# A change to a kernel

A Trainium2 kernel in Tile. Each change is traced through the code before it is run; then its result is given, and at the end why.

## The inputs

From the reference program:

~~~python
D_MODEL = 1024
BATCH = 1
SEQ = 1024
DEPTH = 1
SSD_D_INNER = 1024
SSD_HEAD_DIM = 64
SSD_HEADS = SSD_D_INNER // SSD_HEAD_DIM
SSD_GROUPS = 2
SSD_D_STATE = 128
SSD_CONV = 4
SSD_CHUNK = 128
SSD_CONV_DIM = SSD_D_INNER + 2 * SSD_GROUPS * SSD_D_STATE
SSD_NORM_EPS = 1e-5
DA_HEADS = 8
DA_HEAD_DIM = 64
DA_WIDTH = DA_HEADS * 2 * DA_HEAD_DIM
ROPE_THETA = 500000.0
ROPE_DIM = DA_HEAD_DIM // 4
Q_BLOCK = 128
SUBLN_EPS = 1e-5
D_FF = 2816
FFN_CONV = 3
N_BRANCH = 2
NORM_EPS = 1e-6
IN_SPLITS = (
    SSD_D_INNER,
    SSD_D_INNER + SSD_CONV_DIM,
    SSD_D_INNER + SSD_CONV_DIM + SSD_HEADS,
    SSD_D_INNER + SSD_CONV_DIM + SSD_HEADS + DA_WIDTH,
    SSD_D_INNER + SSD_CONV_DIM + SSD_HEADS + 2 * DA_WIDTH,
    SSD_D_INNER + SSD_CONV_DIM + SSD_HEADS + 3 * DA_WIDTH,
)
IN_WIDTH = SSD_D_INNER + SSD_CONV_DIM + SSD_HEADS + 3 * DA_WIDTH + N_BRANCH * D_MODEL
kernel_name = 'hybrid_ssd_diffattn_gated_convffn'
~~~

The reference program's inputs, by name, type and shape:

~~~text
x: float32 [1, 1024, 1024]
c: float32 [1, 1024]
w_ada: float32 [1, 1024, 6144]
b_ada: float32 [1, 6144]
pre_norm1_w: float32 [1, 1024]
w_in: float32 [1, 1024, 7696]
conv_ssd_w: float32 [1, 4, 1536]
conv_ssd_b: float32 [1, 1536]
dt_bias: float32 [1, 16]
a_log: float32 [1, 16]
d_skip: float32 [1, 16]
ssd_norm_w: float32 [1, 1024]
w_ssd_o: float32 [1, 1024, 1024]
lambda_q1: float32 [1, 64]
lambda_k1: float32 [1, 64]
lambda_q2: float32 [1, 64]
lambda_k2: float32 [1, 64]
subln_w: float32 [1, 128]
w_attn_o: float32 [1, 1024, 1024]
w_out: float32 [1, 1024, 1024]
post_norm1_w: float32 [1, 1024]
pre_norm2_w: float32 [1, 1024]
w_up: float32 [1, 1024, 5632]
conv_ffn_w: float32 [1, 3, 5632]
conv_ffn_b: float32 [1, 5632]
w_down: float32 [1, 2816, 1024]
post_norm2_w: float32 [1, 1024]
~~~

## The kernel

This version passes the check below. Parts that the changes do not touch are left out, as marked.

~~~python
import math
from collections import deque
from contextlib import ExitStack
import numpy as np
import concourse.bass as bass
import concourse.tile as tile
from concourse import mybir
from concourse._compat import with_exitstack
F32 = mybir.dt.float32
F32R = mybir.dt.float32r
AF = mybir.ActivationFunctionType
ALU = mybir.AluOpType
AX = mybir.AxisListType
P = 128
D = 1024
S = 1024
HALF = 512
KD = D // P
NH = 16
# ... lines 20 to 22 left out
LAM_INIT = 0.8 - 0.6 * math.exp(-0.3 * 0)
NEG = -1.0e30
V_B1S, V_B1C, V_PN1, V_CW, V_CB, V_SUB, V_FW, V_FB = 0, 8, 16, 24, 72, 84, 85, 217
# ... lines 26 to 32 stand in the diff
        self.free_list = list(range(n))
        self.of = {}
    def get(self, name, dtype=F32, shape=(P, D)):
        k = self.free_list.pop(0)
        t = self.pool.tile(list(shape), dtype, tag=f"s{k}", name=name, bufs=1)
        self.of[id(t)] = (k, t)
        return t
# ... lines 40 to 45 left out
    def put(self, *tiles):
# ... lines 47 to 64 stand in the diff
        return pmm.tile([P, 2, HALF], F32, tag="mm", name=name, bufs=2)
    def ps_wa(name):
        return pp.tile([P, HALF], F32, tag="wa", name=name, bufs=2)
    def ps_wb(name):
        return pp.tile([P, HALF], F32, tag="wb", name=name, bufs=1)
    def ps_wc(name):
        return pp.tile([P, HALF], F32, tag="wc", name=name, bufs=1)
    def split(hi, lo, raw):
        A.activation(hi, raw, AF.Copy)
        V.tensor_tensor(lo, raw, hi.bitcast(F32), op=ALU.subtract)
    def load_block(ap, name):
        raw = wp.tile([P, KD, P], F32, tag="wraw", name=f"{name}_raw", bufs=3)
        SP.dma_start(raw.rearrange("p k c -> p (k c)"), ap)
        hi = wp.tile([P, KD, P], F32R, tag="whi", name=f"{name}_hi", bufs=4)
        lo = wp.tile([P, KD, P], F32R, tag="wlo", name=f"{name}_lo", bufs=4)
        split(hi, lo, raw)
        return hi, lo
    def load_moving(src, k0, nk, c0, w, name):
        raw = wp.tile([P, nk, w], F32, tag="wraw", name=f"{name}_raw", bufs=3)
        SP.dma_start(raw, src[k0 * P : (k0 + nk) * P, c0 : c0 + w].rearrange("(k p) c -> p k c", p=P))
        hi = wp.tile([P, nk, w], F32R, tag="whi", name=f"{name}_hi", bufs=4)
        lo = wp.tile([P, nk, w], F32R, tag="wlo", name=f"{name}_lo", bufs=4)
# ... lines 87 to 90 left out
        for i, ((lh, ll), (rh, rl)) in enumerate(pairs):
# ... lines 92 to 98 left out
    def dump(name, ap):
        if dbg is not None and name in dbg:
            SP.dma_start(dbg[name], ap)
    xts = [SL.get(f"xt{i}") for i in range(8)]
# ... lines 103 to 117 stand in the diff
        G.tensor_tensor(dst, dst, nhalf[:, : dst.shape[-1]], op=ALU.pow)
    scl = const("scl", [P, KD])
    A.activation(scl, cT, AF.Silu)
    hT = [[new_hl(f"hT{k}_{h}") for h in range(2)] for k in range(KD)]
    ss1 = const("ss1", [P, 8])
    rs1 = const("rs1", [P, 8])
    diag = SL.get("diag", F32, (P, 8, P))
    crow = SL.get("crow")
    adat = [[SL.get(f"ada{s}{n}") for n in "ac"] for s in range(3)]
    rrow = SL.get("rrow", F32, (P, 2, HALF))
    raw3 = SL.get("wf3_raw", F32, (P, KD, P))
    KH = KD // 2
# ... lines 130 to 142 left out
        A.activation(junk_a, xts[i], AF.Square, accum_out=ss1[:, i : i + 1])
    def dot(out, in0, in1, junk, first=0.0):
        V.tensor_tensor_reduce(out=junk, in0=in0, in1=in1, scale=1.0, scalar=first, op0=ALU.mult, op1=ALU.add, accum_out=out)
# ... lines 146 to 170 left out
    def high_h(k, half, src=None):
        xh, hi = xh_of(k, half), hT[k][half][:, 0, :]
# ... lines 173 to 181 left out
    raw0 = [wp.tile([P, KD, P], F32, tag="wraw", name=f"wf{b}_raw", bufs=3) for b in range(3)] + [raw3]
    w0 = [[wp.tile([P, KD, P], F32R, tag=f"w{n}", name=f"wf{b}_{n}", bufs=4) for n in ("hi", "lo")] for b in range(NF)]
# ... lines 184 to 194 left out
    def products(k, half, blocks=range(NF)):
# ... lines 196 to 203 left out
        for _ in range(n):
# ... lines 205 to 207 left out
        gw[j] = wp.tile([P, KD, P], F32, tag="wraw", name=f"wgs{j}_raw", bufs=3)
        SP.dma_start(gw[j].rearrange("p k c -> p (k c)"), a["w_gate"][j])
    def gate_split(j, own=False):
# ... lines 211 to 213 left out
            hi, lo = [wp.tile([P, KD, P], F32R, tag=f"w{n}", name=f"wgs{j}_{n}", bufs=4) for n in ("hi", "lo")]
# ... lines 215 to 217 left out
    def pair_sum(n, k):
# ... lines 219 to 225 left out
        else:
            V.scalar_tensor_tensor(part(r21, k), part(r21, k), col(k + KH), part(r22, k), op0=ALU.add, op1=ALU.subtract)
    order = (("b11", "X"), ("b21", "Z"), ("t2", "X"), ("t1", "Y"), ("t3", "X"), ("b22", "Y"), ("t4", "X"))
    pairs = [("gs", 4, 5), ("rope", 0, 0), ("gs", 6, 7), ("rope", 1, 1), ("gs", 8, 9), ("qk", 2, 2), ("gs", 10, 11)]
    pairs += [("qk", 3, 3), ("gs", 12, 13), ("gs", 14, 15)] + [("xbc", b, b + 1) for b in range(2, 12, 2)]
    HX = {"b11": [hT[k][0] for k in range(KH)], "b21": [hT[k + KH][0] for k in range(KH)], "b22": [hT[k + KH][1] for k in range(KH)]}
# ... lines 232 to 239 stand in the diff
    gsd = [dp.tile([P, S], F32, tag=f"gsd{j}", name=f"gsd{j}") for j in range(8)]
    gad = [dp.tile([P, S], F32, tag=f"gad{j}", name=f"gad{j}") for j in range(8)]
    msd = [dp.tile([P, S], F32, tag=f"msd{j}", name=f"msd{j}") for j in range(8)]
    atd = [dp.tile([P, S], F32, tag=f"atd{j}", name=f"atd{j}") for j in range(8)]
    x1d = [dp.tile([P, D], F32, tag=f"x1d{i}", name=f"x1d{i}") for i in range(8)]
# ... lines 245 to 251 stand in the diff
    kld = dp.tile([2, 64, 8, S], F32, tag="kld", name="kld")
    acd = dp.tile([1, 8, NH, P], F32, tag="acd", name="acd")
    rowd = [dp.tile([1, D], F32, tag=f"rowd{i}", name=f"rowd{i}") for i in range(2)]
    xcd = dp.tile([P, 8, KD, P], F32, tag="xcd", name="xcd")
    h12d = [dp.tile([P, S], F32, tag=f"h12d{k}", name=f"h12d{k}") for k in range(KH)]
    def store_qk(kind, b, hi, lo, tok=slice(0, S)):
        hi, lo = [t if t is None else t.bitcast(F32) for t in (hi, lo)]
# ... lines 259 to 265 left out
        while r < P:
            m, d0 = divmod((b - 2) * P + r, 48)
            n = min(48 - d0, P - r)
            pieces.append((m, 16 + d0, r, n))
            r += n
        for m, d0, r, n in pieces:
            for src, dst, dd in ((hi, qd, 0), (lo, qd, 64)) if kind == "w_q" else ((hi, khd, 0), (lo, kld, 0)):
                SP.dma_start(dst[m // 8, dd + d0 : dd + d0 + n, m % 8, tok], src[r : r + n, :])
    def gate_out(ps, half, dst, vev):
# ... lines 275 to 298 stand in the diff
    def x_load():
# ... lines 300 to 303 left out
        src = {"gs": ("w_gate", "w_gate"), "xbc": ("w_xbc", "w_xbc"), "qk": ("w_q", "w_k"), "rope": ("w_q", "w_k")}[kind]["fv".index(n)]
        t = xw[n, m] = wp.tile([P, 2, KH, P], F32, tag="wraw", name=f"xw{n}{m}", bufs=3)
# ... lines 306 to 316 left out
        t = xhl[m, p] = wp.tile([P, 2, KH, P], F32R, tag=("whi", "wlo")[i % 2], name=f"xw{m}_{order[p][0]}", bufs=4)
# ... lines 318 to 322 left out
        (a11, a12), (a21, a22) = [[xw[n, m][:, h] for h in range(2)] for n in "fv"]
        (s2, s1), (s3, s4) = [[t[:, h] for h in range(2)] for t in sab]
        o, x_, y_, op = ((s1, a21, a22, ALU.add), (s2, s1, a11, ALU.subtract), (s3, a11, a21, ALU.subtract), (s4, a12, s2, ALU.subtract))[i]
        V.tensor_tensor(o, x_, y_, op=op)
# ... lines 327 to 333 left out
        n, bk = order[p]
        o, t = xbank[m][bk], xhl[m, p]
        first = p in (0, 1, 3)
# ... lines 337 to 342 left out
    n_ada, n_ald = 0, 0
    adac = const("adac", [P, 4 * KD])
    gcol = const("gcol", [P, 2 * KD])
# ... lines 346 to 356 left out
        src = ada_of.pop(n_ada)
# ... lines 358 to 421 left out
    def gate_half(j, half):
        ps = ps_wa(f"gs{j}_{half}")
        block_half(ps, gw[j], hT, half)
        return ps
    def hi_of(n, k, src):
# ... lines 427 to 460 stand in the diff
        load_x(3)
# ... lines 462 to 548 left out
        for n, (k, half) in enumerate(units):
# ... lines 550 to 583 left out
            if n == 6:
                for j in range(KH):
# ... lines 586 to 594 stand in the diff
        cgv = [None, [SL.get(f"xc{n}1") for n in "gv"]]
        pair_sum("t2", 3)
        pg = gate_half(2, 0)
        gate_out(pg0[1], 1, gsd[0], vev)
        hi_of("t2", 3, r22)
        lo_of("t2", 1, r22)
# ... lines 601 to 605 left out
        for half in range(2):
# ... lines 607 to 647 left out
        evs_x = [SL.get(f"xevs{i}", F32, (P, 2, HALF)) for i in range(2)]
        SL.put(*b12)
        cgv[0] = [SL.get(f"xc{n}0") for n in "gv"]
# ... lines 651 to 654 left out
        def ps_x(i, name):
            return pmx.tile([P, HALF], F32, tag=f"x{i}", name=name, bufs=1)
        for m, (kind, *_) in enumerate(pairs):
# ... lines 658 to 663 left out
            for p in range(7):
# ... lines 665 to 692 left out
                    V.tensor_tensor(cv[:, HALF:], bank["X"], ev_[:, 0, :], op=ALU.add)
# ... lines 694 to 696 left out
                    V.tensor_tensor(cg[:, HALF:], bank["Y"], ev_[:, 1, :], op=ALU.add)
# ... lines 698 to 705 left out
                if p in ada_at.get(m, ()):
# ... lines 707 to 709 left out
                    if m == 1 and p == 6:
                        SL.put(*adas)
                        rop.extend(SL.get(n) for n in ("ropc", "rops"))
# ... lines 713 to 727 stand in the diff
                        z_split(0)
                    elif p == 5:
                        z_sum(0, 0)
# ... lines 731 to 747 stand in the diff
        t0 = f(sp0_)
        t1 = sp1_
        x_ = f(dtr)
        A.activation(aexp, rows[:, R_AL : R_AL + NH], AF.Exp)
        V.scalar_tensor_tensor(t0, x_, -1.0, x_, op0=ALU.mult, op1=ALU.min)
# ... lines 753 to 755 left out
        V.tensor_scalar(t1, t0, 2.0, None, op0=ALU.add)
# ... lines 757 to 759 left out
        V.tensor_tensor(t0, t0, t1, op=ALU.mult)
        yield
        V.tensor_tensor(t1, t0, t0, op=ALU.mult)
# ... lines 763 to 771 left out
        V.tensor_tensor(dtf, dtf, t0, op=ALU.mult)
        yield
        V.scalar_tensor_tensor(dtf, x_, 0.0, dtf, op0=ALU.max, op1=ALU.add)
        yield
# ... lines 776 to 782 stand in the diff
        A.activation(f(ea), f(acum), AF.Exp)
        A.activation(f(cd), pa[:, CH : 2 * CH], AF.Exp)
        V.tensor_tensor(f(dte), pa[:, CH : 2 * CH], f(acum), op=ALU.subtract)
        A.activation(f(dte), f(dte), AF.Exp)
# ... lines 787 to 793 stand in the diff
        SP.dma_start(acd[0].rearrange("c h l -> h c l"), at_[:NH, :].rearrange("h (c l) -> h c l", l=P))
        SL.put(at_)
    RH = NH // 2
    def load_decay(u):
        if u < 16:
            c, g = divmod(u, 2)
# ... lines 800 to 806 stand in the diff
        if own is not None:
            hi, lo = own
        else:
            hi = wp.tile([P, 2, HALF], F32R, tag="whi", name=f"wv{vh}_{kp}_hi", bufs=4)
            lo = wp.tile([P, 2, HALF], F32R, tag="wlo", name=f"wv{vh}_{kp}_lo", bufs=4)
        wv[vh, kp] = hi, lo
# ... lines 813 to 818 left out
    dec = None
    def ada_end():
        vcol = lambda v0: vec[:, v0 : v0 + KD]
        V.scalar_tensor_tensor(a2c, a2c, 1.0, vcol(V_PN2), op0=ALU.add, op1=ALU.mult)
# ... lines 823 to 871 stand in the diff
        for _ in range(n):
            next(dec, None)
# ... lines 874 to 876 left out
    def new_b12(ks):
        for k in ks:
# ... lines 879 to 884 stand in the diff
        z_split(3)
# ... lines 886 to 892 stand in the diff
        ada_end()
        z_mms(0, 2)
        z_keep(0, "X", 1)
# ... lines 896 to 899 left out
        z_load("a11", 1)
        z_load("a21", 1)
        z_mms(0, 3)
        z_keep(0, "Y", 0)
        z_split(6)
        z_load("a12", 1)
# ... lines 906 to 984 stand in the diff
    BT, CT = [xbcT[8], xbcT[9]], [xbcT[10], xbcT[11]]
# ... lines 986 to 994 left out
    ssy = const("ssy", [P, 8, 2])
# ... lines 996 to 1002 left out
        for _ in range(min(n, len(bg))):
# ... lines 1004 to 1010 left out
        for vh in range(2):
# ... lines 1012 to 1042 left out
        was[n] = wp.tile([P, 4, QW], F32, tag="wraw", name=f"was{n}", bufs=3)
# ... lines 1044 to 1049 left out
        a11, a21, a22, a12 = (t[:, i, :] for i in range(4))
        V.tensor_tensor(a22, a21, a22, op=ALU.add)
        V.tensor_tensor(a21, a11, a21, op=ALU.subtract)
        V.tensor_tensor(a11, a22, a11, op=ALU.subtract)
        V.tensor_tensor(a12, a12, a11, op=ALU.subtract)
# ... lines 1055 to 1064 left out
    def fill(n):
        for _ in range(n):
            next(stream, None)
# ... lines 1068 to 1110 left out
        py = ps_wb(f"py{c}_{g}")
# ... lines 1112 to 1172 left out
            raws[n] = wp.tile([P, KD, P], F32, tag="wraw", name=f"{kind}{j}_raw", bufs=3)
            SP.dma_start(raws[n].rearrange("p k c -> p (k c)"), a[kind][j])
    def split_later(n):
# ... lines 1176 to 1178 left out
        raw = raws.pop(n)
        hi = wp.tile([P, KD, P], F32R, tag="whi", name=f"{kind}{j}_hi", bufs=4)
        lo = wp.tile([P, KD, P], F32R, tag="wlo", name=f"{kind}{j}_lo", bufs=4)
# ... lines 1182 to 1197 left out
    with tc.manual_schedule(engines={EN.PE, EN.DVE, EN.Activation, EN.SP}):
        chunk_in(0)
        fill(2)
# ... lines 1201 to 1210 stand in the diff
        V.tensor_tensor(nlam, lams[:, 1:2], lams[:, 0:1], op=ALU.subtract)
        V.tensor_scalar(nlam, nlam, -LAM_INIT, None, op0=ALU.add)
        subw = const("subw", [P, 1])
        V.tensor_scalar(subw, vec[:, V_SUB : V_SUB + 1], 1.0 - LAM_INIT, None, op0=ALU.mult)
        load_z(0)
        fill(6)
        for u in range(16):
            nxt = u + 1 < 16
# ... lines 1219 to 1268 left out
    vt = [SL.take(t, f"vt{i}", F32, (P, 8, P)) for i, t in enumerate((M[1], yt[2]))]
    thl = [[SL.get(f"tq{n}{i}", F32R) for n in ("hi", "lo")] for i in range(2)]
    pt_ = [[SL.get(f"p{b}_{s}") for s in range(2)] for b in range(2)]
    mw = SL.get("mw")
    ssum = const("ssum", [P, 2, 2])
    nmx = const("nmx", [P, 2, 2])
# ... lines 1275 to 1280 stand in the diff
            V.scalar_tensor_tensor(lo, ps, qscale[kind], hi.bitcast(F32), op0=ALU.mult, op1=ALU.subtract)
            store_qk(kind, b, hi, lo, slice(half * HALF, (half + 1) * HALF))
            finished.add(("low", kind, b, half))
        lows.append(f_)
# ... lines 1285 to 1293 left out
    def load_yT(k, half):
        SL.put(hT[k][half])
        yT[k][half] = new_hl(f"yT{k}_{half}")
        SP.dma_start(yT[k][half].bitcast(F32), ytd[:, 2 * k : 2 * k + 2, half * HALF : (half + 1) * HALF])
# ... lines 1298 to 1305 left out
    def dense_stream():
        for i, (n, half) in enumerate(units):
# ... lines 1308 to 1323 left out
            for k in range(KD):
# ... lines 1325 to 1327 left out
                T.matmul(ps, w[1][:, k, :], xh_, start=False, stop=(k == KD - 1))
# ... lines 1329 to 1336 stand in the diff
                gated(j, half, ps)
# ... lines 1338 to 1359 left out
    def fill(n):
        for _ in range(n):
            next(stream, None)
    items = [(j, i) for j in range(8) for i in range(8)]
    def masked_min(sc, L, col):
        V.tensor_tensor_reduce(out=sc, in0=sc, in1=mw[:, S - L :], scale=1.0, scalar=3.0e38, op0=ALU.add, op1=ALU.min, accum_out=col)
    def scores(t, behind=None):
        j, i = items[t]
        emitted["scores"] += 1
        qs_, ks_, kl = qst[j % 2], kst[j % 2], klo[j % 2]
# ... lines 1370 to 1377 stand in the diff
            sc = ps_mm(f"sc{j}_{i}")
            for s in range(2):
                mms(sc[:, s, :], s)
            if behind is not None:
                behind()
# ... lines 1383 to 1389 stand in the diff
            behind()
        for s in range(2):
            sc = scs[s]
            masked_min(sc[:, :L], L, nmx[:, bq, s : s + 1])
            if s == 0:
                A.activation(pr[s][:, :L], sc[:, :L], AF.Exp, scale=-1.0, bias=nmx[:, bq, s : s + 1], accum_out=ssum[:, bq, s : s + 1])
        return sc
    def probs(t, sc, n_bg):
        i = items[t][1]
        L, bq = (i + 1) * P, i % 2
        pr = pt_[bq]
# ... lines 1401 to 1412 left out
        for n0 in range(0, L, HALF):
            ksl = slice(n0, min(L, n0 + HALF))
            V.scalar_tensor_tensor(pr[0][:, ksl], pr[1][:, ksl], coef[:, bq : bq + 1], pr[0][:, ksl], op0=ALU.mult, op1=ALU.add)
    def transposes(t, k0):
        j, i = items[t]
        nk = min(4, i + 1 - k0)
# ... lines 1419 to 1425 left out
    def values(t, k0, at, nk):
        j, i = items[t]
        grp, qi = divmod(i, 4)
# ... lines 1429 to 1433 left out
    def norm_o(j, grp):
        po, r0 = po_of[j, grp], rsm[:, grp, :, 0]
        A.copy(ob, po)
        def first():
            V.tensor_tensor(sqt, r0, r0, op=ALU.mult)
            V.tensor_tensor(sqt, sqt, sso, op=ALU.mult)
# ... lines 1440 to 1446 stand in the diff
        bg.extendleft([(("norm", j, grp), second), (None, lambda: None), (None, lambda: None), (None, first), (None, lambda: None), (None, squares)])
    def out_o(j, grp):
        need(("norm", j, grp))
        ptr = ps_wb(f"ot{j}_{grp}")
        for qi in range(4):
            T.transpose(ptr[:, qi * P : (qi + 1) * P], ob[:, qi, :], ident)
# ... lines 1453 to 1455 left out
        A.activation(oe, ptr, AF.Copy, scale=subw)
# ... lines 1457 to 1466 left out
    def a_sum(n, k):
        x_, y_ = [quarter(q, k) for q in minus[n]]
        V.tensor_tensor(quarter(homes[n], k), x_, y_, op=ALU.subtract)
# ... lines 1470 to 1484 left out
        for _ in range(min(n, len(prep))):
# ... lines 1486 to 1494 left out
        t = aw[kind, m] = wp.tile([P, 2, KH, P], F32, tag="wraw", name=f"wao{kind}{m}", bufs=3)
# ... lines 1496 to 1514 left out
        t = ahl[m, p] = wp.tile([P, 2, KH, P], F32R, tag=("whi", "wlo")[n_ahl % 2], name=f"wao{m}_{order[p][0]}", bufs=4)
        n_ahl += 1
        split(t[:, 0], t[:, 1], a_left(m, p))
    def a_mms(m, p, ks=range(KH)):
        n, bk = order[p]
        o, t = abank[m][bk], ahl[m, p]
        first = p in (0, 1, 3)
# ... lines 1522 to 1528 left out
    def gate_in(m, half=0):
# ... lines 1530 to 1533 left out
    def gate_c(j, half, src=None):
# ... lines 1535 to 1550 left out
    with tc.manual_schedule(engines={EN.PE, EN.DVE, EN.Activation, EN.Pool}):
        for n in range(NFIRST - 6):
            fill(1)
            if n == 1:
# ... lines 1555 to 1561 stand in the diff
                turn_y(7, 1, ps_wc)
# ... lines 1563 to 1565 left out
        osb = SL.get("osb", F32, (P, 2, 4, P))
        ob, oe = osb[:, 0], osb[:, 1].rearrange("p q d -> p (q d)")
# ... lines 1568 to 1570 left out
        fill(6)
        pend = None
        for t, (j, i) in enumerate(items):
            quota = (j * sum(share) + sum(share[: i + 1])) * nfill // (8 * sum(share)) - done
            done += quota
# ... lines 1576 to 1601 stand in the diff
                SL.put(*qst[0], *kst[0], *klo[0], vt[0])
                for r in range(2):
                    r_get(r, 0)
# ... lines 1605 to 1611 stand in the diff
                pend = (j, i // 4)
            elif i % 4 == 2:
                pend = None
        SL.put(*pt_[0], *qst[1], *kst[1], *klo[1], *pt_[1], vt[1], *aTs, mw)
# ... lines 1616 to 1697 left out
            V.tensor_tensor(mraw[2 * m + 1][:, H1], abank[m]["X"], evq(m, 0), op=ALU.add)
# ... lines 1699 to 1708 left out
            V.tensor_tensor(mraw[2 * m][:, H1], abank[m]["Y"], evq(m, 1), op=ALU.add)
# ... lines 1710 to 1719 left out
            raw = wp.tile([P, 2, HALF], F32, tag="wraw", name=f"wo1_{kp}_raw", bufs=3)
# ... lines 1721 to 1760 left out
                    V.tensor_tensor(mv[:, H1], bank["X"], evq(m, 0), op=ALU.add)
                    aw_split(m + 1, 1)
                else:
                    V.tensor_tensor(mg[:, H1], bank["Y"], evq(m, 1), op=ALU.add)
# ... lines 1765 to 1802 left out
        a11, a12, a21, a22 = ra[:, 0], ra[:, 1], rb[:, 0], rb[:, 1]
        V.tensor_tensor(a22, a21, a22, op=ALU.add)
        V.tensor_tensor(a21, a11, a21, op=ALU.subtract)
        V.tensor_tensor(a11, a22, a11, op=ALU.subtract)
        V.tensor_tensor(a12, a12, a11, op=ALU.subtract)
        for i, (x_, y_) in enumerate(((a11, a22), (a21, a12))):
# ... lines 1809 to 1814 left out
    order = (("b11", "X"), ("b21", "Z"), ("t2", "X"), ("t1", "Y"), ("t3", "X"), ("b22", "Y"), ("t4", "X"))
# ... lines 1816 to 1823 left out
        for _ in range(n):
# ... lines 1825 to 1828 left out
            t = wt[kind, m] = wp.tile([P, 2, KH, P], F32, tag="wraw", name=f"wu{kind}{m}", bufs=3)
# ... lines 1830 to 1855 left out
            t = wp.tile([P, 2, KH, P], F32R, tag=("whi", "wlo")[i % 2], name=name, bufs=4)
# ... lines 1857 to 1867 left out
        (a11, a12), (a21, a22) = [[wt[n, m][:, h] for h in range(2)] for n in "fv"]
# ... lines 1869 to 1988 left out
    with tc.manual_schedule(engines={EN.PE, EN.DVE, EN.Activation, EN.Pool}):
# ... lines 1990 to 2198 left out
        def left_part(p, kp):
# ... lines 2200 to 2202 left out
            nk = min(2, KF - 2 * kp)
# ... lines 2204 to 2209 left out
            src = gld[n] if n[0] == "a" else gld["s12" if n in ("s1", "s2") else "s34"][:, :, 1 - int(n[1]) % 2, :]
            SP.dma_start(st[:, :nk], src[:, 2 * kp : 2 * kp + nk, :])
            split(hi[:, :nk], lo[:, :nk], st[:, :nk])
        def right_part(p, kp):
            n = downs[p][1]
            nk = min(2, KF - 2 * kp)
            if n[0] == "b":
# ... lines 2217 to 2225 stand in the diff
            return hi, lo
        def down_mms(p, kp, q):
            rn, bk = downs[p][1:]
            more = rn in ("t2", "t3", "t4", "b22")
            o = dbank[bk][q]
# ... lines 2231 to 2238 left out
        wd = {}
# ... lines 2240 to 2382 left out
def host_arrays(i):
# ... lines 2384 to 2389 left out
    z, xbc, dtc, q, k, v, gates = np.split(w_in, [1024, 2560, 2576, 3600, 4624, 5648], axis=1)
# ... lines 2391 to 2398 left out
    rows = np.concatenate([f("dt_bias"), f("a_log"), f("d_skip"), f("lambda_q1"), f("lambda_k1"), f("lambda_q2"), f("lambda_k2")])[None]
# ... lines 2400 to 2405 left out
    return {
        "x": np.ascontiguousarray(i["x"])[0],
        "cT": np.ascontiguousarray(np.ascontiguousarray(i["c"])[0].reshape(8, 128).T),
        "w_ada": np.ascontiguousarray(f("w_ada")[:, 2048:].reshape(1024, 4, 8, 128).transpose(1, 2, 3, 0)),
        "w_ada1": np.ascontiguousarray(f("w_ada")[:, :2048].reshape(1024, 2, 8, 128).transpose(2, 1, 3, 0)),
        "xT": np.ascontiguousarray(np.ascontiguousarray(i["x"])[0].T).reshape(8, 128, 1024),
        "vec": np.ascontiguousarray(vec),
# ... lines 2413 to 2419 stand in the diff
        "w_gate": blocks(gates),
# ... lines 2421 to 2442 left out
~~~

## The check

Each version is built for the chip and then run in the instruction-level simulator with its race detector on. The run must end, and the outputs must be finite and agree with the reference within bounds. A version can fail by a data race, a semaphore race, a deadlock, NaN or inf, wrong values, a read of memory that it has not written, or a refusal by the build. The simulator fills memory that was never written with NaN and refuses most reads of bytes that still belong to an earlier tile. Tile gives a tile its slot at its first write; tiles of one tag take their slots in the order in which the code first writes them, while other ready work may be reordered; a deadlock over slots is found when the kernel is built. The race detector takes semaphore waits and drains, with what follows from them, as order. Queue order serves between TensorE's matmuls and transposes, except in the row-tile case below; on another engine it does not order a compute instruction's write after an earlier compute instruction's read, whatever the distance. It also counts as data races, when nothing orders them, two engines on one PSUM bank and 32-partition quadrant, reads included; two matmuls from different row tiles of one tiling mode into one bank and quadrant; and two Pool instructions in which different Q7 cores both read or both write the same 16 partitions, the cores being counted from each operand's start partition. A wait on an engine's compute instruction covers its earlier compute instructions. Most reads of SBUF or PSUM bytes last written under another tensor's name are refused, padding included.

## Change 1, to the kernel above

~~~diff
--- before.py
+++ after.py
@@ -26,7 +26,7 @@
 V_BA, V_PN2, V_PO1, V_PO2 = 261, 293, 301, 309
 NVEC = 317
 R_DTB, R_AL, R_DS, R_LAM = 0, 16, 32, 48
-NROW = 48 + 256
+NROW = 48
 class Slots:
     def __init__(self, pool, n):
         self.pool = pool
@@ -47,18 +47,27 @@
         for t in tiles:
             k, _ = self.of.pop(id(t))
             self.free_list.append(k)
+class Ring:
+    def __init__(self, pool):
+        self.pool = pool
+    def tile(self, shape, dtype, **kw):
+        n = math.prod(shape[1:])
+        t = self.pool.tile([P, D + 64], dtype, **kw)[:, :n]
+        return t.rearrange("p (a b) -> p a b", b=shape[2]) if len(shape) == 3 else t.rearrange("p (a b c) -> p a b c", b=shape[2], c=shape[3])
 @with_exitstack
 def kernel_body(ctx: ExitStack, tc: tile.TileContext, a: dict, out: bass.AP, dbg=None):
     nc = tc.nc
     V, A, G, T, SP = nc.vector, nc.scalar, nc.gpsimd, nc.tensor, nc.sync
+    cq = ctx.enter_context(tc.tile_pool(name="cq", bufs=1))
+    wp = Ring(ctx.enter_context(tc.tile_pool(name="wp", bufs=1)))
+    sp = ctx.enter_context(tc.tile_pool(name="sp", bufs=1))
     cp = ctx.enter_context(tc.tile_pool(name="cp", bufs=1))
-    wp = ctx.enter_context(tc.tile_pool(name="wp", bufs=1))
-    sp = ctx.enter_context(tc.tile_pool(name="sp", bufs=1))
     pp = ctx.enter_context(tc.tile_pool(name="pp", bufs=1, space=bass.MemoryType.PSUM))
     dp = ctx.enter_context(tc.tile_pool(name="dp", bufs=1, space=bass.MemoryType.DRAM))
     SL = Slots(sp, NSLOT)
     def const(name, shape, dtype=F32):
-        return cp.tile(shape, dtype, tag=name, name=name)
+        pool = cq if name in ("cT", "nhalf", "aexp", "ident", "adac", "gcol", "ssy") else cp
+        return pool.tile(shape, dtype, tag=name, name=name)
     pairs_of_banks = ExitStack()
     pmm = pairs_of_banks.enter_context(tc.tile_pool(name="pmm", bufs=1, space=bass.MemoryType.PSUM))
     def ps_mm(name):
@@ -103,15 +112,16 @@
     def load_x(i):
         SP.dma_start(xts[i], a["x"][i * P : (i + 1) * P, :])
     cT = const("cT", [P, KD])
+    nhalf = const("nhalf", [P, 8])
+    aexp = const("aexp", [P, NH])
+    ident = const("ident", [P, P])
+    ones = const("ones", [P, P])
     SP.dma_start(cT, a["cT"])
     load_x(0)
-    ident = const("ident", [P, P])
     SP.dma_start(ident, a["ident"])
     load_x(1)
     vec = const("vec", [P, NVEC])
-    ones = const("ones", [P, P])
     V.memset(ones, 1.0)
-    nhalf = const("nhalf", [P, 8])
     V.memset(nhalf, -0.5)
     def rstd_of(dst, ss, mean_scale, eps):
         V.tensor_scalar(dst, ss, mean_scale, eps, op0=ALU.mult, op1=ALU.add)
@@ -232,8 +242,6 @@
     b12 = [hT[k][1] for k in range(KH)]
     qscale = {"w_q": -0.125, "w_k": 1.0}
     rows = const("rows", [P, NROW])
-    tri = const("tri", [P, P])
-    maskbig = const("maskbig", [P, P])
     zdh = [dp.tile([P, 4, D], F32, tag=f"zd{h}", name=f"zd{h}") for h in range(2)]
     vd = [dp.tile([P, D], F32, tag=f"vd{i}", name=f"vd{i}") for i in range(8)]
     ytd = dp.tile([P, 2 * KD, S], F32, tag="ytd", name="ytd")
@@ -245,7 +253,7 @@
     KF = NFF // 2
     gld = {n: dp.tile([P, KF, HALF], F32, tag=f"gld_{n}", name=f"gld_{n}") for n in ("a11", "a12", "a22")}
     gld |= {n: dp.tile([P, KF, 2, HALF], F32, tag=f"gld_{n}", name=f"gld_{n}") for n in ("s12", "s34")}
-    wtd = [dp.tile([P, KF, 2, HALF], F32, tag=f"wtd_{i}", name=f"wtd_{i}") for i in range(2)]
+    wtd = [dp.tile([P, KF, HALF], F32, tag="wtd_0", name="wtd_0"), dp.tile([P, KF, 2, HALF], F32, tag="wtd_1", name="wtd_1")]
     wsa = [[dp.tile([P, 2, HALF], F32, tag=f"wsa{m}_{i}", name=f"wsa{m}_{i}") for i in range(2)] for m in range(4)]
     qd = dp.tile([2, P, 8, S], F32, tag="qd", name="qd")
     khd = dp.tile([2, 64, 8, S], F32, tag="khd", name="khd")
@@ -275,24 +283,40 @@
         e = vev[:, half, :]
         A.activation(e, ps, AF.Tanh, scale=0.5)
         SP.dma_start(dst[:, half * HALF : (half + 1) * HALF], e)
-    ZW = (D + NH) // 4
+    ZW = (264, 256)
     zleft, zop = {}, {}
     def z_load(n, g):
-        kh, h = int(n[2]) - 1, int(n[1]) - 1
-        c0 = 2 * ZW * h + ZW * g
-        t = zxr.rearrange("p (k c) -> p k c", c=ZW) if n == "a22" else wp.tile([P, KH, ZW], F32, tag="wraw", name=f"wz{n}{g}", bufs=3)
-        SP.dma_start(t, a["w_zdt"][kh * HALF : (kh + 1) * HALF, c0 : c0 + ZW].rearrange("(k p) c -> p k c", p=P))
+        kh, h, w = int(n[2]) - 1, int(n[1]) - 1, ZW[g]
+        c0 = 2 * ZW[0] * g + w * h
+        src = a["w_zdt"][kh * HALF : (kh + 1) * HALF, c0 : c0 + w].rearrange("(k p) c -> p k c", p=P)
+        if n == "a22":
+            t = [z22[i][:, :, :w] for i in range(2)]
+            for i in range(2):
+                SP.dma_start(t[i], src[:, 2 * i : 2 * i + 2, :])
+        else:
+            whole = wp.tile([P, KH, w], F32, tag="wraw", name=f"wz{n}{g}", bufs=3)
+            SP.dma_start(whole, src)
+            t = [whole]
         zleft[n, g] = t
     def z_sum(i, g):
         a11, a12, a21, a22 = (zleft[n, g] for n in ("a11", "a12", "a21", "a22"))
         o, x_, y_, op = ((a21, a21, a22, ALU.add), (a11, a21, a11, ALU.subtract), (a21, a22, a11, ALU.subtract), (a12, a12, a11, ALU.subtract))[i]
-        V.tensor_tensor(o, x_, y_, op=op)
+        if i % 2:
+            V.tensor_tensor(o[0], x_[0], y_[0], op=op)
+            return
+        for h in range(2):
+            ks = slice(2 * h, 2 * h + 2)
+            piece = lambda t: t[h] if len(t) == 2 else t[0][:, ks]
+            V.tensor_tensor(piece(o), piece(x_), piece(y_), op=op)
     def z_split(i):
         g, p = divmod(i, 7)
-        n = order[p][0]
-        hi = wp.tile([P, KH, ZW], F32R, tag="whi", name=f"wz{g}{n}_hi", bufs=4)
-        lo = wp.tile([P, KH, ZW], F32R, tag="wlo", name=f"wz{g}{n}_lo", bufs=4)
-        split(hi, lo, zleft[("a11", "a12", "a11", "a21", "a21", "a12", "a22")[p], g])
+        n, w = order[p][0], ZW[g]
+        hi = wp.tile([P, KH, w], F32R, tag="whi", name=f"wz{g}{n}_hi", bufs=4)
+        lo = wp.tile([P, KH, w], F32R, tag="wlo", name=f"wz{g}{n}_lo", bufs=4)
+        src = zleft[("a11", "a12", "a11", "a21", "a21", "a12", "a22")[p], g]
+        for h, t in enumerate(src):
+            ks = slice(KH // len(src) * h, KH // len(src) * (h + 1))
+            split(hi[:, ks], lo[:, ks], t)
         zop[i] = hi, lo
     xw, xhl, xbank = {}, {}, {}
     x_loads = [(n, m) for m in range(len(pairs)) for n in "fv"]
@@ -427,34 +451,33 @@
         A.activation(HX[n][k][:, 0, :], part(src, k), AF.Copy)
     def lo_of(n, k, src):
         V.tensor_tensor(HX[n][k][:, 1, :], part(src, k), HX[n][k][:, 0, :].bitcast(F32), op=ALU.subtract)
-    wdr = []
-    wset = lambda k: wdr[1] if k == 9 else wdr[0]
+    wdr = [None] * 2
+    dn_set = {0: 0, 1: 0} | {k: k % 2 for k in range(2, 7)} | {7: 0, 8: 0, 9: 1, 10: 0}
+    def new_wdr(i, name):
+        wdr[i] = [SL.get(f"{name}{j}", F32, (P, 2, HALF)) for j in range(2)]
     def down_load(k, i):
         r0 = (k + KF * i) * P
-        SP.dma_start(wset(k)[i].rearrange("p h c -> p (h c)"), a["w_down"][r0 : r0 + P, :])
-    def down_sum(k, i):
-        (b11, b12), (b21, b22) = [(t[:, 0, :], t[:, 1, :]) for t in wset(k)]
-        o, x_, y_ = ((b11, b12, b11), (b12, b22, b12), (b22, b22, b11), (b21, b21, b22))[i]
-        V.tensor_tensor(o, x_, y_, op=ALU.subtract)
-        if i % 2 == 1:
-            SP.dma_start(wtd[i // 2][:, k, :, :], wset(k)[i // 2])
-    n_dn, n_dl = 0, 0
-    dn_loads = [(k, i) for k in (0, 1, 2, 3, 4, 5, 6, 7, 8, 10) for i in range(2)]
+        SP.dma_start(wdr[dn_set[k]][i].rearrange("p h c -> p (h c)"), a["w_down"][r0 : r0 + P, :])
+    n_dn = 0
     def down(what):
-        nonlocal n_dn, n_dl
+        nonlocal n_dn
         for x_ in what:
-            if x_ == "s":
-                down_sum(*divmod(n_dn, 4))
-                n_dn += 1
-            else:
-                down_load(*dn_loads[n_dl])
-                n_dl += 1
-    down_at = {(2, 4): "l", (2, 6): "l", (3, 2): "s", (3, 3): "s", (3, 4): "s", (3, 5): "l", (3, 6): "s", (4, 0): "l", (4, 1): "s", (4, 2): "s", (4, 3): "s"}
-    down_at |= {(4, 4): "ls", (4, 5): "l", (4, 6): "s", (5, 0): "s", (5, 2): "s", (5, 4): "s"}
-    down_at |= {(9, 4): "l", (9, 5): "l", (10, 2): "s", (10, 3): "s", (10, 4): "s", (10, 5): "ls", (10, 6): "l"}
-    for m in (11, 12, 13):
-        down_at |= {(m, 1): "s", (m, 2): "s", (m, 3): "s", (m, 4): "ls", (m, 5): "l"}
-    down_at |= {(14, 1): "s", (14, 2): "s"}
+            if isinstance(x_, tuple):
+                down_load(*x_)
+                continue
+            k, i = divmod(n_dn, 3)
+            n_dn += 1
+            (b11, b12), (b21, b22) = [(t[:, 0, :], t[:, 1, :]) for t in wdr[dn_set[k]]]
+            o, x_, y_ = ((b11, b12, b11), (b22, b22, b11), (b21, b21, b22))[i]
+            V.tensor_tensor(o, x_, y_, op=ALU.subtract)
+            if i == 0:
+                SP.dma_start(wtd[0][:, k], b11)
+            elif i == 2:
+                SP.dma_start(wtd[1][:, k], wdr[dn_set[k]][1])
+    down_at = {(2, 4): [(0, 0)], (2, 6): [(0, 1)], (3, 2): "s", (3, 3): "s", (3, 4): "s", (3, 5): [(1, 0)], (4, 0): [(1, 1)], (4, 2): "s", (4, 4): "s", (4, 6): "s"}
+    down_at |= {(9, 4): [(2, 0)], (9, 5): [(2, 1)], (10, 3): ["s", (3, 0)], (10, 4): ["s", (3, 1)], (10, 6): ["s", (4, 0)]}
+    for m in range(11, 15):
+        down_at |= {(m, 0): ["s"] + [(m - 7, 1)] * (m > 10 and m < 14), (m, 3): "s", (m, 6): ["s"] + [(m - 6, 0)] * (m < 13)}
     EN = mybir.EngineType
     with tc.manual_schedule(engines={EN.PE, EN.DVE, EN.Activation, EN.SP}):
         load_x(2)
@@ -586,9 +609,7 @@
                     SP.dma_start(h12d[j], b12[j].rearrange("p h t -> p (h t)").bitcast(F32))
             if n == 9:
                 x_load()
-        SP.dma_start(rows, a["rows"].broadcast_to([P, NROW]))
-        SP.dma_start(tri, a["tri"])
-        SP.dma_start(maskbig, a["maskbig"])
+        SP.dma_start(rows, a["rows"][:, :NROW].broadcast_to([P, NROW]))
         x_load()
         SL.put(diag, *[t for p_ in adat for t in p_], rrow, raw3, *xT.values())
         vev1 = SL.get("vev1", F32, (P, 2, HALF))
@@ -713,15 +734,15 @@
                         swt.extend(SL.get(f"sw{n}") for n in range(2))
                         SP.dma_start(rop[0], a["ropc"])
                         SP.dma_start(rop[1], a["rops"])
-                if (m, p) in ((2, 4), (9, 4)):
-                    wdr[:] = [[SL.get(f"wdr0{j}", F32, (P, 2, HALF)) for j in range(2)]]
+                if (m, p) in ((2, 4), (9, 4), (10, 3)):
+                    new_wdr(int(m == 10), f"wdr{m}")
                 down(down_at.get((m, p), ""))
-                if (m, p) == (5, 6):
-                    SL.put(*wdr[0])
+                if (m, p) in ((5, 1), (14, 2)):
+                    SL.put(*wdr[int(m == 14)])
                 if last:
                     if p == 3:
                         SL.put(*sab)
-                        zxr = SL.get("zxr", F32, (P, KH * ZW))
+                        z22 = [SL.get(f"z22{i}", F32, (P, 2, HALF)) for i in range(2)]
                     for n in {1: ("a11",), 2: ("a21",), 3: ("a12", "a22")}.get(p, ()):
                         z_load(n, 0)
                     if p == 4:
@@ -731,17 +752,17 @@
                         z_split(1)
         m = len(pairs) - 1
         A.copy(cgv[m % 2][1][:, :HALF], xbank[m]["X"])
-        SL.put(*evs_x, *cgv[(m - 1) % 2])
-    zev = [SL.get(f"zev{i}", F32, (P, 4, ZW)) for i in range(2)]
-    zout = [SL.get(f"zout{i}", F32, (P, 4, ZW)) for i in range(2)]
+        SL.put(*evs_x, *cgv[(m - 1) % 2], *wdr[0])
+    zev = [[SL.get(f"zev{i}{j}", F32, (P, 2, ZW[0])) for j in range(2)] for i in range(2)]
     sm1 = SL.get("sm1", F32, (P, 8, 8, NH))
     sm2 = SL.get("sm2", F32, (P, 1024))
     dtr, dt, la, acum, ea, cd, dte, sp0_ = (sm1[:, n] for n in range(8))
     sp1_ = sm2[:, 256:384]
     cbm = sm2[:, 384:640].rearrange("p (g l) -> p g l", g=2)
     btok = sm2[:, 640:896].rearrange("p (g l) -> p g l", g=2)
-    growt = sm2[:, :P]
-    aexp = const("aexp", [P, NH])
+    growt = cbm[:, 0]
+    tri = sm2[:, 896:1024]
+    lamr = sm2[:, :256]
     CH = 8 * NH
     f = lambda t: t.rearrange("p c h -> p (c h)")
     def decays_a():
@@ -776,7 +797,7 @@
         V.scalar_tensor_tensor(la, dt, -1.0, aexp[:, None, :].broadcast_to([P, 8, NH]), op0=ALU.mult, op1=ALU.mult)
         yield
     def decays_b():
-        pa = ps_x(1, "acum_ps")
+        pa = ps_x(0, "acum_ps")
         T.matmul(pa[:, :CH], tri, f(la), start=True, stop=True)
         T.matmul(pa[:, CH : 2 * CH], ones, f(la), start=True, stop=True)
         V.tensor_copy(f(acum), pa[:, :CH])
@@ -787,7 +808,7 @@
     def decays_c():
         at_ = SL.get("acs")
         for half in range(2):
-            pt = ps_x((3, 1)[half], f"acT_ps{half}")
+            pt = ps_x(2 + half, f"acT_ps{half}")
             for q in range(4):
                 T.transpose(pt[:NH, q * P : (q + 1) * P], acum[:, 4 * half + q, :], ident)
             V.tensor_copy(at_[:NH, half * HALF : (half + 1) * HALF], pt[:NH, :])
@@ -800,7 +821,7 @@
             SP.dma_start(M[u % 3], acd[:, c, g * RH : (g + 1) * RH, :].broadcast_to([P, RH, P]))
     wv = {}
     def fetch_v(vh, kp):
-        raw = zxr[:, :D].rearrange("p (k c) -> p k c", c=HALF) if (vh, kp) == (0, 3) else wp.tile([P, 2, HALF], F32, tag="wraw", name=f"wv{vh}_{kp}_raw", bufs=3)
+        raw = z22[0] if (vh, kp) == (0, 3) else wp.tile([P, 2, HALF], F32, tag="wraw", name=f"wv{vh}_{kp}_raw", bufs=3)
         SP.dma_start(raw, a["w_v"][2 * kp * P : (2 * kp + 2) * P, vh * HALF : (vh + 1) * HALF].rearrange("(k p) c -> p k c", p=P))
         return raw
     def split_v(vh, kp, raw, own=None):
@@ -823,49 +844,53 @@
         V.scalar_tensor_tensor(gcol[:, :KD], adac[:, :KD], 0.5, vcol(V_PO1), op0=ALU.mult, op1=ALU.mult)
         V.tensor_tensor(gcol[:, KD:], adac[:, 3 * KD :], vcol(V_PO2), op=ALU.mult)
     def ada_turn():
-        pr = ps_wb("adat")
+        pr = ps_wc("adat")
         T.transpose(pr[: 2 * KD, :P], gcol, ident)
         V.tensor_copy(growt[: 2 * KD, :], pr[: 2 * KD, :P])
         for n in range(2):
             SP.dma_start(rowd[n].rearrange("o (k p) -> (o k) p", p=P), growt[n * KD : (n + 1) * KD, :])
     last_pair = len(pairs) - 1
     zbank = {}
-    def z_banks(g, bk, p, qs=range(4)):
-        own = (lambda q: ps_x((0, 2, 3, 1)[q], f"z{g}{p}_{q}")) if (bk == "X") == (g == 0) else (lambda q: (ps_wa, ps_wa, ps_wb, ps_wc)[q](f"z{g}{p}_{q}"))
-        for q in qs:
-            zbank[g, bk, q] = own(q)[:, :ZW]
-    def z_mms(g, p, qs=range(4)):
+    def z_mms(g, p):
         n, bk = order[p]
         bk = "X" if bk == "X" else "Y"
         first = p in (0, 1, 3)
-        if first:
-            z_banks(g, bk, p, qs)
         wh, wl = zop[7 * g + p]
-        for q in qs:
-            o = zbank[g, bk, q]
+        for q in range(4):
+            if first:
+                name = f"z{g}{p}_{q}"
+                if (bk == "X") == (g == 0):
+                    zbank[g, bk, q] = ps_x((0, 2, 3)[q], name) if q < 3 else ps_wb(name)
+                else:
+                    zbank[g, bk, q] = ps_x(1, name) if q == 2 else (ps_wa, ps_wc, None, ps_wa)[q](name)
+            o = zbank[g, bk, q][:, : ZW[g]]
             tsl = slice(q * P, (q + 1) * P)
             for k in range(KH):
                 xh_, xl_ = HX[n][k][:, 0, tsl], HX[n][k][:, 1, tsl]
                 T.matmul(o, xh_, wh[:, k, :], start=(k == 0 and first), stop=False, skip_group_check=not first)
                 T.matmul(o, xh_, wl[:, k, :], start=False, stop=False, skip_group_check=not first)
                 T.matmul(o, xl_, wh[:, k, :], start=False, stop=(k == KH - 1), skip_group_check=not first)
-    def z_keep(g, bk, e, qs=range(4)):
-        for q in qs:
-            A.copy(zev[e][:, q, :], zbank[g, bk, q])
-    def z_out(g, h, half, bk, e, o):
-        t = zout[o]
+    def z_keep(g, bk, e):
+        w = ZW[g]
+        for q in range(4):
+            A.copy(zev[e][q // 2][:, q % 2, :w], zbank[g, bk, q][:, :w])
+    def z_out(g, h, half, bk, e, plain=False):
+        w = ZW[g]
         lo = NH if g == 0 and h == 0 else 0
-        for q in range(4):
-            if e is None:
-                A.activation(t[:, q, :], zbank[g, bk, q], AF.Silu)
-            else:
-                V.tensor_tensor(t[:, q, :], zbank[g, bk, q], zev[e][:, q, :], op=ALU.add)
-        if lo:
-            V.tensor_tensor(dtr[:, 4 * half : 4 * half + 4, :], t[:, :, :NH], rows[:, None, R_DTB : R_DTB + NH].broadcast_to([P, 4, NH]), op=ALU.add)
-        if e is not None:
-            A.activation(t[:, :, lo:], t[:, :, lo:], AF.Silu)
-        z0 = 2 * ZW * h + ZW * g + lo - NH
-        SP.dma_start(zdh[half][:, :, z0 : z0 + ZW - lo], t[:, :, lo:])
+        z0 = (0, 504, 248, 768)[2 * g + h]
+        for i in range(2):
+            t = zev[e][i]
+            for q in (2 * i, 2 * i + 1):
+                d, src = t[:, q % 2, :w], zbank[g, bk, q][:, :w]
+                if plain:
+                    A.activation(d, src, AF.Silu)
+                else:
+                    V.tensor_tensor(d, src, d, op=ALU.add)
+            if lo:
+                V.tensor_tensor(dtr[:, 4 * half + 2 * i : 4 * half + 2 * i + 2, :], t[:, :, :NH], rows[:, None, R_DTB : R_DTB + NH].broadcast_to([P, 2, NH]), op=ALU.add)
+            if not plain:
+                A.activation(t[:, :, lo:w], t[:, :, lo:w], AF.Silu)
+            SP.dma_start(zdh[half][:, 2 * i : 2 * i + 2, z0 : z0 + w - lo], t[:, :, lo:w])
     def run_decays(n):
         nonlocal dec
         dec = dec or decays_a()
@@ -879,6 +904,8 @@
             hT[k][1] = new_hl(f"b12_{k}")
             SP.dma_start(hT[k][1].rearrange("p h t -> p (h t)").bitcast(F32), h12d[k])
     with tc.manual_schedule(engines={EN.PE, EN.DVE, EN.Activation, EN.SP}):
+        SP.dma_start(tri, a["tri"])
+        SP.dma_start(lamr, a["rows"][:, R_LAM : R_LAM + 256].broadcast_to([P, 256]))
         z_mms(0, 0)
         z_sum(1, 0)
         z_split(2)
@@ -886,7 +913,7 @@
         z_keep(0, "X", 0)
         posts(0)
         z_mms(0, 1)
-        z_out(0, 0, 0, "Y", 0, 0)
+        z_out(0, 0, 0, "Y", 0)
         z_sum(2, 0)
         z_split(4)
         posts(1)
@@ -906,79 +933,76 @@
         z_load("a22", 1)
         posts(5, 6, 7)
         SL.put(*cgv[last_pair % 2])
-        down("ss")
+        new_wdr(0, "wdrz")
+        down([(7, 0), (7, 1)])
         z_mms(0, 4)
-        z_out(0, 1, 1, "X", 0, 1)
+        z_out(0, 1, 1, "X", 0)
         z_split(7)
-        down("ll")
         z_mms(0, 5)
-        z_out(0, 0, 1, "Y", 1, 0)
+        z_out(0, 0, 1, "Y", 1)
         z_split(8)
         z_sum(0, 1)
         down("s")
         z_mms(0, 6)
-        z_out(0, 1, 0, "X", None, 1)
+        z_out(0, 1, 0, "X", 0, True)
         z_sum(1, 1)
         z_split(9)
-        run_decays(10)
+        run_decays(12)
+        down(["s", (8, 0)])
         z_mms(1, 0)
-        z_keep(1, "X", 0)
+        z_keep(1, "X", 1)
         z_split(10)
         z_sum(3, 1)
         v_raw.append(fetch_v(0, 0))
-        run_decays(11)
+        run_decays(12)
+        assert next(dec, None) is None
+        down("s")
         z_mms(1, 1)
-        z_out(1, 0, 0, "Y", 0, 0)
-        run_decays(5)
+        z_out(1, 0, 0, "Y", 1)
+        decays_b()
         z_sum(2, 1)
         z_split(11)
+        down([(8, 1)])
         v_raw.append(fetch_v(0, 1))
         z_mms(1, 2)
-        z_keep(1, "X", 1)
-        assert next(dec, None) is None
-        decays_b()
+        z_keep(1, "X", 0)
+        decays_c()
         z_split(12)
         SL.put(*HX["t2"])
-        wdr.append([SL.get(f"wdr1{j}", F32, (P, 2, HALF)) for j in range(2)])
-        down_load(9, 0)
-        down("sss")
+        new_wdr(1, "wdry")
+        down([(9, 0), (9, 1), "s", "s"])
         v_raw.append(fetch_v(0, 2))
-        z_mms(1, 3, (0, 1))
-        decays_c()
-        z_mms(1, 4, (0, 1))
-        z_keep(1, "Y", 0, (0, 1))
-        z_mms(1, 3, (2, 3))
-        z_keep(1, "Y", 0, (2, 3))
+        z_mms(1, 3)
+        z_keep(1, "Y", 1)
         z_split(13)
         v_raw.append(fetch_v(0, 3))
         SL.put(*HX["t1"])
         xch = [SL.get(f"xch{i}", F32, (P, KD, P)) for i in range(2)]
         zown = [SL.get(f"zown{n}", F32R, (P, 2, HALF)) for n in range(2)]
-        M = [SL.get(f"M{n}", F32, (P, NH // 2, P)) for n in range(3)]
+        M = [SL.get(f"M{n}", F32, (P, RH, P)) for n in range(3)]
         SP.dma_start(xch[0], xcd[:, 0])
-        down_load(9, 1)
-        down("ll")
-        z_mms(1, 4, (2, 3))
-        z_out(1, 1, 1, "X", 0, 1)
+        down(["s", (10, 0)])
+        z_mms(1, 4)
+        z_out(1, 1, 1, "X", 1)
         split_v(0, 0, v_raw.pop(0), zown)
-        down("ss")
+        down(["s", "s", (10, 1)])
         SL.put(*HX["t3"])
         for n in range(3):
             load_decay(n)
         SP.dma_start(xch[1], xcd[:, 1])
         z_mms(1, 5)
-        z_out(1, 0, 1, "Y", 1, 0)
+        z_out(1, 0, 1, "Y", 0)
         split_v(0, 1, v_raw.pop(0))
         split_v(0, 2, v_raw.pop(0))
         down("ss")
         new_b12((0, 1))
         z_mms(1, 6)
-        z_out(1, 1, 0, "X", None, 1)
+        z_out(1, 1, 0, "X", 1, True)
         split_v(0, 3, v_raw.pop(0))
-        down("ssss")
+        down("ss")
         new_b12((2, 3))
-    assert n_ada == 32 and n_dn == 4 * KF
-    SL.put(*HX["t4"], *zev, *zout, zxr, *wdr[0], *wdr[1])
+    assert n_ada == 32 and n_dn == 3 * KF
+    SL.put(*HX["t4"], *zev[0], *zev[1], *z22, *wdr[0], *wdr[1])
     singles.close()
     pairs_of_banks = ExitStack()
     pmm = pairs_of_banks.enter_context(tc.tile_pool(name="pmm2", bufs=1, space=bass.MemoryType.PSUM))
@@ -1201,10 +1225,10 @@
         chunk_decay(0)
         chunk_mask(0, 0)
         chunk_mask(0, 1)
-        lamt = sm2[:, :P].rearrange("p (a d) -> p a d", d=64)
+        rl = lamr.rearrange("p (a b d) -> p a b d", a=2, b=2)
+        lamt = rl[:, :, 0, :]
         lams = const("lams", [P, 2])
         nlam = const("nlam", [P, 1])
-        rl = rows[:, R_LAM : R_LAM + 256].rearrange("p (a b d) -> p a b d", a=2, b=2)
         V.tensor_tensor(lamt, rl[:, :, 0, :], rl[:, :, 1, :], op=ALU.mult)
         V.reduce_sum(lams, lamt, axis=AX.X)
         A.activation(lams, lams, AF.Exp)
@@ -1275,6 +1299,7 @@
     rsm = const("rsm", [P, 2, 4, 2])
     coef = const("coef", [P, 2])
     sso = const("sso", [P, 4])
+    sqj = const("sqj", [P, P])
     sqt = const("sqt", [P, 4])
     def low_part(kind, b, half, ps, hi, lo):
         def f_():
@@ -1329,8 +1354,8 @@
                 r = (8 * (i - 12) + k) % 32
                 if 12 <= i < 16 and r % 4 == 3:
                     load_yT(r // 4, 0)
-                elif 16 <= i < 19 and r % 3 == 2:
-                    load_yT(r // 3, 1)
+                elif 16 <= i < 18 and r % 2 == 1:
+                    load_yT(r // 2, 1)
                 if k < KD - 1:
                     yield
             if kind == "w_ssd_o":
@@ -1370,8 +1395,8 @@
         L, bq, tsl = (i + 1) * P, i % 2, slice(i * P, (i + 1) * P)
         pr = pt_[bq]
         def mms(sc, s):
-            for n0 in range(0, L, HALF):
-                n1 = min(L, n0 + HALF)
+            cuts = [0, 2 * P, L] if L == HALF + P else [*range(0, L, HALF), L]
+            for n0, n1 in zip(cuts, cuts[1:]):
                 T.matmul(sc[:, n0:n1], qs_[s][:, tsl], ks_[s][:, n0:n1], start=True, stop=False)
                 T.matmul(sc[:, n0:n1], qs_[s][:, tsl], kl[s][:, n0:n1], start=False, stop=True)
         if L <= HALF:
@@ -1383,7 +1408,8 @@
             for s in range(2):
                 masked_min(sc[:, s, :L], L, nmx[:, bq, s : s + 1])
             return sc
-        scs = [ps_mm(f"sc{j}_{i}_{s}").rearrange("p h t -> p (h t)") for s in range(2)]
+        lead = 2 * P if L == HALF + P else 0
+        scs = [ps_mm(f"sc{j}_{i}_{s}").rearrange("p h t -> p (h t)")[:, lead:] for s in range(2)]
         for s in range(2):
             mms(scs[s], s)
         if behind is not None:
@@ -1440,7 +1466,7 @@
             rstd_of(sqt, sqt, 1.0 / P, 1e-5)
         def squares():
             for qi in range(4):
-                A.activation(osb[:, 1, qi, :], ob[:, qi, :], AF.Square, accum_out=sso[:, qi : qi + 1])
+                A.activation(sqj, ob[:, qi, :], AF.Square, accum_out=sso[:, qi : qi + 1])
         def second():
             V.tensor_tensor(sqt, sqt, r0, op=ALU.mult)
             V.tensor_tensor(ob, ob, sqt[:, :, None].broadcast_to([P, 4, P]), op=ALU.mult)
@@ -1555,7 +1581,7 @@
                 turn_y(6, 1, ps_wc)
                 load_heads(0)
                 V.memset(mw[:, : S - P], 0.0)
-                V.tensor_copy(mw[:, S - P :], maskbig)
+                SP.dma_start(mw[:, S - P :], a["maskbig"])
             elif n == 8:
                 turn_y(7, 0)
             elif n == 9:
@@ -1576,26 +1602,29 @@
             f1 = (quota + 1) // 2
             nxt = t + 1 < len(items)
             x = {}
+            early = {0: 1, 1: 1, 2: 1, 3: 2, 4: 2, 7: 2}.get(i, 0) if nxt else 0
             def first_turn():
+                fill(1 if early else 0 if nxt else 2)
                 x[0] = transposes(t, 0)
             if nxt:
                 sc = scores(t + 1, first_turn)
             else:
                 first_turn()
-            fill(f1)
             f2 = (quota - f1 + 1) // 2
+            fill(f1 - (early == 1))
             if i >= 4:
                 x[4] = transposes(t, 4)
             if nxt:
                 probs(t + 1, sc, 2)
             run_bg(1)
             values(t, 0, *x[0])
-            fill(f2)
+            f3 = quota - f1 - f2
+            fill(f2 - (early == 2) + (f3 if i == 6 else 0))
             if i % 4 == 2 and pend is not None:
                 out_o(*pend)
             if i >= 4:
                 values(t, 4, *x[4])
-            fill(quota - f1 - f2)
+            fill(0 if i == 6 else f3)
             run_bg(1)
             emitted["values"] += 1
             if t == 55:
@@ -1605,7 +1634,7 @@
                 r_get(1, KH - 1, False)
             elif 56 < t < 63:
                 prepare(1)
-            if j < 7 and i == (4 if j == 0 else 3):
+            if j < 7 and i == (3 if j == 0 else 2):
                 load_heads(j + 1)
             if i % 4 == 3:
                 norm_o(j, i // 4)
@@ -2217,9 +2246,16 @@
                 r, c = int(n[1]) - 1, int(n[2]) - 1
                 return load_moving(a["w_down"], r * KF + 2 * kp, nk, c * HALF, HALF, f"wd{n}_{kp}")
             raw = wp.tile([P, 2, HALF], F32, tag="wraw", name=f"wd{n}_{kp}_raw", bufs=3)
-            i = int(n[1]) - 1
-            r, c = ((0, 0), (1, 1), (0, 1), (1, 0))[i]
-            SP.dma_start(raw[:, :nk], wtd[r][:, 2 * kp : 2 * kp + nk, c, :])
+            if n == "t3":
+                top = wp.tile([P, 2, HALF], F32, tag="wraw", name=f"wd{n}_{kp}_top", bufs=3)
+                for r, t in enumerate((top, raw)):
+                    r0 = (r * KF + 2 * kp) * P
+                    SP.dma_start(t[:, :nk], a["w_down"][r0 : r0 + nk * P, HALF:].rearrange("(k p) c -> p k c", p=P))
+                V.tensor_tensor(raw[:, :nk], raw[:, :nk], top[:, :nk], op=ALU.subtract)
+            elif n == "t1":
+                SP.dma_start(raw[:, :nk], wtd[0][:, 2 * kp : 2 * kp + nk, :])
+            else:
+                SP.dma_start(raw[:, :nk], wtd[1][:, 2 * kp : 2 * kp + nk, int(n == "t2"), :])
             hi = wp.tile([P, 2, HALF], F32R, tag="whi", name=f"wd{n}_{kp}_hi", bufs=4)
             lo = wp.tile([P, 2, HALF], F32R, tag="wlo", name=f"wd{n}_{kp}_lo", bufs=4)
             split(hi[:, :nk], lo[:, :nk], raw[:, :nk])
@@ -2413,7 +2449,7 @@
         "rows": rows,
         "snw": f("ssd_norm_w")[None],
         "w_xbc": blocks(xbc),
-        "w_zdt": np.ascontiguousarray(np.concatenate([dtc, z], axis=1)),
+        "w_zdt": np.ascontiguousarray(np.concatenate([dtc, z[:, :248], z[:, 504:768], z[:, 248:504], z[:, 768:]], axis=1)),
         "w_q": blocks(q[:, rot_first]),
         "w_k": blocks(k[:, rot_first]),
         "w_v": np.ascontiguousarray(v),
~~~

### Trace

1. Hunks in order.
   - `NROW` becomes 48, so the `rows` tile shrinks.
   - New `Ring` pads wraw/whi/wlo to `D + 64` = 1088 floats. New pool `cq`, and consts are declared earlier.
   - `tri` and `maskbig` consts go. `wtd[0]` loses a half.
   - z products: `ZW = (264, 256)`, two `z22` slot tiles, `z_sum`/`z_split` in pieces.
   - `down`: three sums per k, two `wdr` sets, new timetable.
   - `zev` becomes 2x2 tiles and `zout` goes. `growt`, `tri` and `lamr` live in `sm2`.
   - PSUM: `acum_ps` to x0, `acT_ps` to x2/x3, `adat` to wc, new z bank map.
   - z phase is reordered. Scores at L=640 get `lead`. `sqj` is added. Fills, `load_heads` and `load_yT` move earlier. t3 of `w_down` is formed late. Host columns of `w_zdt` are permuted.

2. Ring shapes. Largest printed requests: `[P, KH, 264]` = 1056, `[P, 2, KH, P]` = 1024. Both fit 1088, and the 3-D and 4-D rearranges cover them. `QW` of `was` is in left-out lines. If the old maximum was 1040 floats, 11 buffers grow by 192 B each, 2112 B; `sqj` adds 512; rows, tri and maskbig give back 2048. The slots lose the 1040-float `zev`/`zout`/`zxr`. The total cannot be formed without NSLOT.

3. Columns of `w_zdt`. Host order: dt 16, z 0:248, 504:768, 248:504, 768:1024, which is 1040 in all. `c0 = 2*ZW[0]*g + w*h` gives 0, 264, 528, 784. `z0 = (0, 504, 248, 768)` with widths 248, 264, 256, 256 lands each block at its own z columns.

4. `z_sum`. i=0 and i=2 involve a22, which has two pieces, so both halves run: `piece` takes `t[0][:, ks]` of the whole ones. i=1 and i=3 use only one-piece tiles. `z_split` at p=6 takes two sources, ks 0:2 and 2:4, covering all of hi/lo. `z_load("a22", 1)` comes after `z_split(6)`, and `fetch_v(0, 3)` into `z22[0]` after `z_split(13)`. No a22 data is lost.

5. Does writing the sum in place destroy a kept `zev`? g=0: keep X in 0, consumed by `z_out(0, 0, 0, "Y", 0)`. Keep X in 1 at p=2. Keep Y in 0 at p=3, consumed at p=4. Pair 1 is consumed at p=5. Plain p=6 uses 0. g=1: X in 1, consumed at p=1; X in 0 at p=2; Y in 1 at p=3, consumed at p=4; 0 consumed at p=5; plain p=6 uses 1. Each is last read by the add that overwrites it. Every column read, `:w` and `:NH`, is written first. `dtr` is filled for both halves, two q at a time, before the decays.

6. PSUM. g=0 X holds x0, x2, x3, wb through p=6; g=0 Y holds wa, wc, x1, wa. g=1 swaps them, and g=1 X starts after g=0's last Y reader at p=5. `decays_b` takes x0 after `z_out(1, 0, 0, "Y", 1)` and before `z_mms(1, 3)`. `decays_c` takes x2 and x3 in the same gap. `adat` on wc fits between p=1's output and p=3, if its left-out call stands there. wb would be live, so the renaming matches. The banks never ask for a slot held by a later reader.

7. Decay generator. Old calls: 10+11+5, then the assert's own `next`. New: 12+12 and the assert's. A bare `yield` also returns None, so that assert does not prove exhaustion. The assert's call also advances it, and `la` is computed before the final yield. Is N, the number of yields, at most 25? Nine printed or alternating ones are visible; lines 763 to 771 are left out and may loop. If N were 26, `decays_b` would read unwritten `la`. This stays open.

8. `down` timetable. k=0 at m=3, p=2,3,4; loads (1,0) and (1,1) follow; k=1 at (4,2),(4,4),(4,6); released at (5,1). k=2 at (10,3),(10,4),(10,6), with set 1 created at (10,3) before load (3,0). m=11: k=3, load (4,1), then (5,0). m=12: k=4, (5,1), (6,0). m=13: k=5, (6,1). m=14: k=6. Set 1 is freed at (14,2), after k=5 ended at (13,6). 21 sums. z phase: k=7 loaded, i=0; i=1 then load (8,0), whose b11 is no longer needed; i=2; (8,1); k=8 i=0,1; i=2 and (10,0); k=9 i=0,1 and (10,1); i=2; k=10 three sums. 12 more gives 33 = 3*11, so the assert holds.

9. `wtd` contents. t1 = b12-b11 in `wtd[0]`; t2 = b22-t1 in the second half of `wtd[1]`; t4 = b21-t2 in the first. t3 = b22-b12, formed from rows r=1 minus r=0 at columns `HALF:`. These equal the removed sums. t3 needs two of three wraw slots; both are used within `right_part` and are held by no later instruction. With nk=1 only `:nk` is touched.

10. Slots. New peak in the z phase: 4 `zev` + 2 `z22` + 2 `wdr` = 8 against 7 before, then +2 for set 1, when `M`, `xch` and `zown` are fetched. That is one more than the old version at the same place. From (10,3) two more are held than before. `free_list.pop(0)` would raise if none is left; NSLOT is hidden, so this is a risk without evidence.

11. `sm2`: lamr 0:256, sp1 256:384, cbm 384:640 (growt inside), btok 640:896, tri 896:1024. Disjoint where printed. tri and lamr are loaded at the head of the z block, before `decays_b` and `lamt`. `lamt` written over its own in0 is elementwise. `mw[:, S - P :]` is now a DMA from `a["maskbig"]`, an existing input.

12. Scores at L=640. lead=256 puts columns 0:256 at 256:512 of bank one and 256:640 at 0:384 of bank two. The Trainium skill's PSUM page limits a matmul to one bank, and this obeys it. `masked_min` uses the sliced view, as does the returned `sc`.

13. `load_yT`: i=16 and 17 give r=1,3,...,15, so k=0..7 once each. The old version freed hT0 at r=2 and hT1 at r=5; the new one frees them at r=1 and r=3, still after block k is last read. `squares` into `sqj` spares `oe`; only its accumulator is used.

14. Fills: the stream only runs ahead. `load_heads` one item earlier reuses buffers of head j-1, whose values were emitted. Whether head j+1's stores are already emitted depends on left-out lines.

15. Weighing: no printed line yields a fault. The riskiest new access is the read of `la` after only 24 steps; the assert's extra `next` covers one more but does not fully close it. Then come the slot count and the earlier `load_heads`. The bank map and sums all agree, so a pass is forecast.

Verdict before the run: it passes the check (chance of passing: 77 in 100).

### Result

The version passed the check. It also gave the right result on a Trainium2 chip.

## Why change 1 passed

A near version produced NaN or inf:

~~~text
NonfiniteError: zd0_152 has 2048 nan elements, 1.5625%
~~~

From that version to this one:

~~~diff
--- before.py
+++ after.py
@@ -878,5 +878,5 @@
         w = ZW[g]
         lo = NH if g == 0 and h == 0 else 0
-        z0 = 504 * h + 248 * g
+        z0 = (0, 504, 248, 768)[2 * g + h]
         for i in range(2):
             t = zev[e][i]
~~~

The easiest place to break is where the four z column blocks are stored. `ZW = (264, 256)` makes them unequal, and the host array now holds dt, `z[:, :248]`, `z[:, 504:768]`, `z[:, 248:504]` and `z[:, 768:]`. With `c0 = 2 * ZW[0] * g + w * h`, the loads start at 0, 264, 528 and 784. Those blocks belong at z columns 0, 504, 248 and 768, which is exactly `z0 = (0, 504, 248, 768)[2 * g + h]`. The stores cover 0:248, 504:768, 248:504 and 768:1024, so all 1024 columns are written once.

The near version had `z0 = 504 * h + 248 * g`. It agrees on three blocks and gives 752 for g = 1, h = 1. Columns 752:768 are written twice and 1008:1024 never. That is 16 of 1024 columns, or 1.5625%, and over 128 partitions it is 2048 elements, the message's figures. The count matches one 128 by 1024 slice of a `zdh[0]` tile, so the flagged access is likely of that slice; the message does not name the pair.

The deciding rule comes from the check's description: never-written memory holds NaN. The offsets come from the code. The near version on a chip: not run.

The trace in hindsight. The forecast was right. Step 3 decided it: starts 0, 264, 528, 784 and destinations 0, 504, 248, 768 recount correctly and cover the near version's failure.

Step 7 is false in "Nine printed or alternating ones are visible": four `yield` lines are printed in `decays_a`. Its open doubt about `la` is settled for this version by the pass, as is the slot doubt of step 10. Step 6 on `adat`, step 13 on when block k is last read, and step 14 on `load_heads` rest partly on left-out lines. Steps 8 and 9 recount correctly: 21 + 12 = 33 sums.

To carry over. When a change splits a matrix into blocks of unequal width and permutes its columns on the host, list each block's source start, width and destination start, and check that the stores cover the destination exactly once.
